# A change to a kernel

A Trainium2 kernel in raw Bass. Each change is traced through the code before it is run; then its result is given, and at the end why.

## The inputs

From the reference program:

~~~python
D_MODEL = 1024
BATCH = 1
SEQ = 1024
DEPTH = 1
DEC_BATCH = 8
DEC_SEQ = 4
PAST_LEN = 1024
PAGE_SIZE = 128
HEAD_DIM = 64
A_HEADS = 8
A_KV_HEADS = 2
A_GROUP = A_HEADS // A_KV_HEADS
IDX_HEADS = 8
IDX_DIM = 64
TOPK_MAX = 256
B_HEADS = 4
N_GROUPS = 3
DILATED_GROUPS = ((128, 1), (512, 4), (2048, 16))
MEM_TOKENS = 256
MEM_HEADS = 4
D_FF = ((8 * D_MODEL // 3 + 255) // 256) * 256
ROPE_THETA = 10000.0
RMS_EPS = 1e-6
BLOCK_Q = 128
A_Q = A_HEADS * HEAD_DIM
A_KV = A_KV_HEADS * HEAD_DIM
IDX_Q = IDX_HEADS * IDX_DIM
B_W = B_HEADS * HEAD_DIM
MEM_W = MEM_HEADS * HEAD_DIM
IN_SPLITS = (A_Q, A_KV, A_KV, IDX_Q, IDX_DIM, IDX_HEADS) + (B_W,) * (3 * N_GROUPS) + (D_MODEL, D_MODEL)
D_IN = sum(IN_SPLITS)
SPLIT_OFFSETS = tuple(int(c) for c in np.cumsum(IN_SPLITS)[:-1])
ATTN_SCALE = HEAD_DIM ** -0.5
IDX_SCALE = (IDX_HEADS * IDX_DIM) ** -0.5
kernel_name = "hybrid_dsa_dilated_gated_decoder_step"
~~~

The reference program's inputs, by name, type and shape:

~~~text
x_prompt: float32 [1, 1024, 1024]
x_sample: float32 [8, 4, 1024]
mem_prompt: float32 [1, 256, 1024]
cache_attn_kv: float32 [1, 80, 128, 2, 2, 64]
cache_idx_k: float32 [1, 80, 128, 64]
cache_win1_kv: float32 [1, 8, 128, 2, 4, 64]
cache_win2_kv: float32 [1, 8, 512, 2, 4, 64]
cache_win3_kv: float32 [1, 8, 1024, 2, 4, 64]
cache_mem_kv: float32 [1, 8, 256, 2, 4, 64]
page_table: int32 [8, 8]
g_mix: float32 [1, 1024]
w_in: float32 [1, 1024, 5704]
w_br_a: float32 [1, 512, 1024]
w_br_b: float32 [1, 256, 1024]
w_out: float32 [1, 1024, 1024]
g_mem: float32 [1, 1024]
w_mem_q: float32 [1, 1024, 256]
w_mem_kv: float32 [1, 1024, 512]
w_mem_o: float32 [1, 256, 1024]
g_ffn: float32 [1, 1024]
w_ffn_in: float32 [1, 1024, 5632]
w_ffn_out: float32 [1, 2816, 1024]
g_final: float32 [1024]
~~~

## The kernel

This version passes the check below. Parts that the changes do not touch are left out, as marked.

~~~python
import numpy as np
import concourse.bass as bass
from concourse import mybir
from contextlib import ExitStack
F32 = mybir.dt.float32
F32R = mybir.dt.float32r
I32 = mybir.dt.int32
ALU = mybir.AluOpType
ACT = mybir.ActivationFunctionType
AX = mybir.AxisListType.X
P = 128
D = 1024
KC = D // P
SEQ = 1024
NT = SEQ // P
DB, DS = 8, 4
NS = DB * DS
T = SEQ + NS
TILES = NT + 1
TP = TILES * P
THIRD = T // 3
PAST, PAGE = 1024, 128
NPG = PAST // PAGE
HD = 64
AH, AKV = 8, 2
IH = 8
BH = 4
GROUPS = ((128, 1), (512, 4), (2048, 16))
MEMT = 256
# ... lines 30 to 36 stand in the diff
C_QA, C_KA, C_VA, C_QI, C_KI, C_WI = 0, 512, 640, 768, 1280, 1344
C_B = 1352
C_GATE = 3656
# ... lines 40 to 47 stand in the diff
    PROJ += [(f"b{_g}0", C_B + ZB * _g, 384, 6), (f"b{_g}1", C_B + ZB * _g + 384, 384, 2)]
GATES = [("gate", C_GATE + 384 * m, min(384, D_IN - C_GATE - 384 * m), 0) for m in range(6)]
COLS = PROJ + GATES
RAW = 2
NIDX = 2
STEPS = [(n, i, None) for n in range(len(PROJ)) for i in range(TILES)]
for _n in range(len(PROJ), len(COLS)):
    STEPS += [(_n, m, third) for m in range(COLS[_n][2] // P) for third in range(3)]
FIRST_STEP = [min(s for s, st in enumerate(STEPS) if st[0] == n) for n in range(len(COLS))] + [len(STEPS)]
SEL_TILES = list(range(TOPK // P, NT))
PAIRS = [(i, hp) for i in reversed(SEL_TILES) for hp in range(IH // 2)]
PAIR_AT = {FIRST_STEP[NIDX] + 1 + p: p for p in range(len(PAIRS))}
SAMPLE_FROM = FIRST_STEP[NIDX] + 2 + len(PAIRS)
PAGES_AT = {SAMPLE_FROM + 2 * b: b for b in range(DB + 1)}
SUM_AT = SAMPLE_FROM + 2 * DB + 2
EARLY = 8
GATE_FROM = FIRST_STEP[len(PROJ)]
WIN_UNITS = [(g, b) for g in range(3) for b in (0, 2, 4, 6, 1, 3, 5, 7)]
# ... lines 66 to 68 left out
for _u in range(len(WIN_UNITS)):
    LOADS_AT.setdefault(GATE_FROM + 3 * _u // 2 - 4, []).append(_u)
NEW_AT, LOGITS_AT, PROBS_AT = GATE_FROM + 24, GATE_FROM + 37, GATE_FROM + 40
READ_AT = {}
for _u in range(len(WIN_UNITS)):
    READ_AT.setdefault(GATE_FROM + 41 + 6 * _u // len(WIN_UNITS), []).append(_u)
TURNS = [s for s in range(FIRST_STEP[NIDX]) if STEPS[s][0] or STEPS[s][1] in SEL_TILES]
SEL_OFF = {}
_o = 0
for _i in SEL_TILES:
    SEL_OFF[_i] = _o
    _o += (_i + 1) * P
SEL_OFF["s"] = _o
NKS = PAST + NS
SEL_COLS = _o + NKS
def constants():
# ... lines 85 to 90 left out
    cos, sin = np.cos(ang).astype(np.float32), np.sin(ang).astype(np.float32)
    rope = np.zeros((TP, 2 * HD), np.float32)
# ... lines 93 to 110 left out
    win[:, 0:P] = np.where(np.arange(P)[None] >= qt[:, None], 0.0, NEG)
    same = qb[:, None] == b[None]
    win[:, 384:416] = np.where(same & (t[None] <= qt[:, None]), 0.0, NEG)
    win[:, 416:448] = win[:, 448:480] = np.where(same & (t[None] == qt[:, None]), 0.0, NEG)
# ... lines 115 to 117 left out
def alloc(nc, ctx):
    def sb(name, shape, dt=F32):
        return ctx.enter_context(nc.sbuf_tensor(name, shape, dt))
# ... lines 121 to 123 left out
    def sem(name):
        handles.append(nc.alloc_semaphore(name))
        return handles[-1]
# ... lines 127 to 130 left out
    ctx.callback(retire)
    return sb, ps, sem
def project_and_select(nc, d, sel, spare):
# ... lines 134 to 141 stand in the diff
        x_in = sb("x_in", [P, 2, D])
        gain = sb("gain", [P, D])
        stat = sb("stat", [P, TILES, 3])
# ... lines 145 to 158 stand in the diff
        w_rows = sb("w_rows", [P, 2])
        qis_row = sb("qis_row", [P, 2, HD])
# ... lines 161 to 167 stand in the diff
        v_new = relu[0:3 * NS, 3, 768:1024]
        q_exp = gain[:, 0:768].rearrange("p (g h e) -> p g h e", g=3, h=BH)
        q_near_t = ki_t[:, 0:768].rearrange("p (g c r) -> p g c r", g=3, c=2)
        k_new_t = ki_t[:, 768:960].rearrange("p (g c r) -> p g c r", g=3, c=2)
        q_near_row = ki_t[:, 960:1152].rearrange("p (g e) -> p g e", g=3)
        win = flat_rope[:, 0:512]
# ... lines 174 to 182 stand in the diff
        pz = ps("pz", [P, 2, 512])
        pt = ps("pt", [P, 2, 512])
        big = ps("big", [P, 2, 1024])
# ... lines 186 to 200 left out
        s_pad = sem("s_pad")
        s_z = sem("s_z")
        s_zev = sem("s_zev")
        s_pool = sem("s_pool")
        s_rot = sem("s_rot")
        s_store = [sem(f"s_store{u}") for u in range(3)]
# ... lines 207 to 213 stand in the diff
        s_pages = sem("s_pages")
        s_row = sem("s_row")
        s_kpage = [sem(f"s_kpage{u}") for u in range(2)]
# ... lines 217 to 220 left out
        s_qst = sem("s_qst")
        s_qstev = sem("s_qstev")
        s_wsel = sem("s_wsel")
# ... lines 224 to 230 stand in the diff
        s_new = sem("s_new")
        s_mul = sem("s_mul")
        s_half = sem("s_half")
# ... lines 234 to 246 left out
        s_ptev = sem("s_ptev")
        s_clear = sem("s_clear")
        s_read = sem("s_read")
# ... lines 250 to 256 stand in the diff
            else:
                sp.wait_ge(s_kpt, b - 1)
# ... lines 259 to 261 left out
        def unit_rows(g, b):
            c = d["cache_win"][g][b]
            if g == 0:
                return c[0:P, :].unsqueeze(1)
# ... lines 266 to 272 stand in the diff
        def rows(i):
            return (i * P, NS if i == NT else P)
        def stores(s):
# ... lines 276 to 284 left out
            def add(dst, a, b):
                out.append((dst, z[0:r, u, a:b]))
            if kind == "qi" and samp:
                add(d["z_qi"][:, 0:256], 0, 256)
            if kind == "qki":
                add(d["new_idx_k_sample"] if samp else d["new_idx_k_prompt"][r0:r0 + r, :], 256, 320)
                if samp:
                    add(d["z_qi"][:, 256:512], 0, 256)
                    out.append((d["z_wi"], wi[0:NS, NT, :]))
# ... lines 294 to 316 left out
        stored, count = [], [0, 0, 0]
        for s in range(len(STEPS)):
            count[s % 3] += 16 * len(stores(s))
            stored.append(count[s % 3])
        stored_all = list(count)
        dots = [(i, 2 * hp + e) for i, hp in PAIRS for e in range(2)]
        with nc.Block() as block:
            @block.sync
            def _(sp):
# ... lines 326 to 338 left out
                def load_near(u):
                    g, b = WIN_UNITS[u]
                    if u == 0:
                        sp.wait_ge(s_ssum, 3)
                        sp.wait_ge(s_sdot, DB)
# ... lines 344 to 349 stand in the diff
                    if u >= 2:
                        sp.wait_ge(s_mul, u - 1)
# ... lines 352 to 354 left out
                def load_new():
# ... lines 356 to 362 left out
                    for g in range(3):
                        new = d["z_b"][g][SEQ:T, :]
# ... lines 365 to 367 left out
                def load_values(u):
                    g, b = WIN_UNITS[u]
                    if u == 2:
                        sp.wait_ge(s_mul, len(WIN_UNITS))
# ... lines 372 to 382 left out
                sp.dma_start(rope[:, :, :], d["rope"].rearrange("(i p) c -> p i c", p=P)).then_inc(s_const, 16)
                sp.dma_start(tri[:, :], d["tri_idx"]).then_inc(s_const, 16)
                sp.dma_start(new_idx[:, :], d["new_idx"]).then_inc(s_const, 16)
                sp.dma_start(row_sel[:, :, :], d["row_sel"].rearrange("p (a c) -> p a c", a=2)).then_inc(s_const, 16)
# ... lines 387 to 396 left out
                last = FIRST_STEP[NIDX] - 1
# ... lines 398 to 400 left out
                for u in range(2):
                    sp.dma_start(w_rows[:, u:u + 1], zw[u].unsqueeze(1)).then_inc(s_row, 16)
# ... lines 403 to 424 left out
            def _(act):
# ... lines 426 to 432 left out
                def norm_stat(i):
                    r0, r = rows(i)
                    act.wait_ge(s_x[i % 2], 16 * (i // 2 + 1))
                    act.activation(relu[0:r, i % 2, :], x_in[0:r, i % 2, :], ACT.Square, accum_out=stat[0:r, i, 0:1]).then_inc(s_ssq, 1)
# ... lines 437 to 440 left out
                def hi_norm(i):
                    r0, r = rows(i)
                    act.wait_ge(s_xt, i + 1)
                    for u in range(2):
                        a = act.activation(n_hi[:, 4 * u:4 * u + 4, r0:r0 + r], big[:, i % 2, 512 * u:512 * u + 512].rearrange("p (k c) -> p k c", c=P)[:, :, 0:r], ACT.Copy)
                    a.then_inc(s_nhi, 1)
                def evac(s):
# ... lines 448 to 452 left out
                    if third is not None:
                        act.activation(z[:, u, 0:THIRD], pz[:, s % 2, 0:THIRD], ACT.Sigmoid).then_inc(s_zev, 1)
# ... lines 455 to 461 stand in the diff
                    if s not in TURNS:
                        return
# ... lines 464 to 467 left out
                    if n == 0:
                        q0 = c0 - 2 * P
                        act.activation(qi_t[:, 0:2, q0:q0 + P], pt[:, q % 2, 0:256].rearrange("p (a c) -> p a c", a=2), ACT.Copy).then_inc(s_ztev, 1)
                    else:
                        if i in SEL_TILES:
                            q0 = c0 - 2 * P
                            act.activation(qi_t[:, 2:4, q0:q0 + P], pt[:, q % 2, 0:256].rearrange("p (a c) -> p a c", a=2), ACT.Copy)
                        act.activation(ki_t[:, c0:c0 + P], pt[:, q % 2, 256:384], ACT.Copy).then_inc(s_ztev, 1)
                def store(s):
# ... lines 477 to 481 left out
                    if COLS[n][0] == "qki":
                        act.wait_ge(s_wi, i + 1)
                    for dst, src in stores(s):
                        act.dma_start(dst, src).then_inc(s_store[s % 3], 16)
                def step(s):
                    n, i, _ = STEPS[s]
                    k = s - FIRST_STEP[n]
                    last = FIRST_STEP[n + 1] - FIRST_STEP[n] - 1
# ... lines 490 to 517 left out
                def relu_pair(p):
                    i, hp = PAIRS[p]
                    n = (i + 1) * P
                    for e in range(2):
                        j = 2 * p + e
                        act.wait_ge(s_dot, p + 1)
                        if j >= 4:
                            act.wait_ge(s_acc, j - 3)
                        act.activation(relu[:, j % 4, 0:n], big[:, e, 0:n], ACT.Relu).then_inc(s_relu, 1)
# ... lines 527 to 558 left out
                def relu_past(u):
                    act.wait_ge(s_sdot, 4 * u + 4)
                    act.wait_ge(s_acc, len(dots))
                    act.activation(srelu[:, u, 0:PAST], big[:, u, :], ACT.Relu).then_inc(s_srelu, 1)
                for s in range(FIRST_STEP[NIDX], len(STEPS)):
                    n, i, third = STEPS[s]
                    k = s - FIRST_STEP[n]
                    last = FIRST_STEP[n + 1] - FIRST_STEP[n] - 1
# ... lines 567 to 592 left out
                    if SUM_AT <= s < SUM_AT + 3:
# ... lines 594 to 596 left out
                        act.activation(sel[0:NS, o:o + THIRD], pt[0:NS, 1, 0:THIRD], ACT.Copy).then_inc(s_scs, 1)
# ... lines 598 to 604 left out
                act.wait_ge(s_read, len(WIN_UNITS))
# ... lines 606 to 614 left out
            def _(pool):
# ... lines 616 to 621 left out
                done = [0]
                def rotate(s):
                    n, i, _ = STEPS[s]
                    nh = COLS[n][3]
                    u = s % 3
# ... lines 627 to 649 stand in the diff
                for s in range(FIRST_STEP[len(PROJ)]):
                    n, i, _ = STEPS[s]
                    if i == 3:
# ... lines 653 to 656 left out
                def products(u):
                    g, b = WIN_UNITS[u]
# ... lines 659 to 674 left out
                for n in range(len(PROJ) + 1, len(COLS) + 1):
                    for j in range(2):
# ... lines 677 to 680 left out
                        if n == len(COLS) - 1 and j == 0:
                            pool.wait_ge(s_logit, len(WIN_UNITS))
                            pool.memset(flat_relu[:, 0:2368], 0.0).then_inc(s_clear, 1)
# ... lines 684 to 690 left out
            def _(dve):
                own = [0]
                def chain(ins):
                    own[0] += 1
                    ins.then_inc(s_dve, 1)
                    dve.wait_ge(s_dve, own[0])
# ... lines 697 to 700 left out
                def normed(i):
                    r0, r = rows(i)
                    dve.wait_ge(s_sqrt, i + 1)
                    chain(dve.reciprocal(stat[0:r, i, 0:1], stat[0:r, i, 1:2]))
                    dve.scalar_tensor_tensor(out=x_in[0:r, i % 2, :], in0=x_in[0:r, i % 2, :], scalar=stat[0:r, i, 0:1],
                                             in1=gain[0:r, :], op0=ALU.mult, op1=ALU.mult).then_inc(s_xn, 1)
                def lo_norm(i):
                    r0, r = rows(i)
                    dve.wait_ge(s_nhi, i + 1)
                    for u in range(2):
                        a = dve.tensor_tensor(n_lo[:, 4 * u:4 * u + 4, r0:r0 + r],
                                              big[:, i % 2, 512 * u:512 * u + 512].rearrange("p (k c) -> p k c", c=P)[:, :, 0:r],
                                              n_hi[:, 4 * u:4 * u + 4, r0:r0 + r].bitcast(F32), ALU.subtract)
# ... lines 714 to 719 left out
                for i in range(TILES):
                    lo_norm(i)
                    if i + 2 < TILES:
# ... lines 723 to 730 stand in the diff
                    acc = sel[:, SEL_OFF[i]:SEL_OFF[i] + n]
                    for e in range(2):
# ... lines 733 to 784 stand in the diff
                                      AX, ALU.add).then_inc(s_logit, 1)
                    if u == 6:
                        dve.wait_ge(s_new, 16 * 11)
# ... lines 788 to 791 left out
                for g in range(3):
                    c, w = P * g, WIN_KEYS[g]
                    dve.tensor_tensor_reduce(out=probs[:, c:c + w], in0=pt[:, 0, c:c + w], in1=win[:, c:c + w], scale=-ATT_SCALE, scalar=3.0e38,
                                             op0=ALU.add, op1=ALU.min, accum_out=st[:, 0, g:g + 1])
                    c = 384 + NS * g
                    t = dve.tensor_tensor_reduce(out=probs[:, c:c + NS], in0=pt[:, 0, c:c + NS], in1=win[:, c:c + NS], scale=-ATT_SCALE,
                                                 scalar=3.0e38, op0=ALU.add, op1=ALU.min, accum_out=st[:, 1, g:g + 1])
                chain(t)
                dve.tensor_tensor(st[:, 2, :], st[:, 0, :], st[:, 1, :], ALU.min).then_inc(s_soft, 1)
                dve.wait_ge(s_soft, 1)
                chain(dve.tensor_reduce(st[:, 7, 0:1], st[:, 2, :], AX, ALU.min))
                dve.tensor_tensor(st[:, 5, :], st[:, 7, 0:1].broadcast_to([P, 3]), st[:, 2, :], ALU.subtract).then_inc(s_diff, 1)
                dve.wait_ge(s_e, 1)
                chain(dve.tensor_tensor(st[:, 8, :], st[:, 3, :], st[:, 4, :], ALU.add))
                dve.wait_ge(s_w, 1)
                chain(dve.tensor_tensor(st[:, 9, :], st[:, 8, :], st[:, 6, :], ALU.mult))
                chain(dve.tensor_reduce(st[:, 7, 1:2], st[:, 9, :], AX, ALU.add))
                chain(dve.reciprocal(st[:, 7, 2:3], st[:, 7, 1:2]))
                chain(dve.tensor_scalar(st[:, 10, :], st[:, 6, :], st[:, 7, 2:3], None, ALU.mult))
# ... lines 811 to 817 left out
            def _(pe):
# ... lines 819 to 863 left out
                pe.wait_ge(s_pad, 1)
# ... lines 865 to 875 left out
                def dot_pair(p):
# ... lines 877 to 881 left out
                    for c in range(0, n, 512):
                        w = min(512, n - c)
                        for e in range(2):
                            lo = e * HD
# ... lines 886 to 944 left out
                def turn_logits():
                    pe.wait_ge(s_logit, len(WIN_UNITS))
# ... lines 947 to 1024 left out
def attend_window(nc, d, km_t, vm):
    ctx = ExitStack()
    with ctx:
        sb, ps, sem = alloc(nc, ctx)
# ... lines 1029 to 1078 left out
        with nc.Block() as block:
            @block.sync
            def _(sp):
# ... lines 1082 to 1094 left out
                for half, kept in enumerate((k_row, vm)):
                    for i in range(2):
                        sp.wait_ge(s_side, SIDE_OF[("z", i, half)])
                        sp.dma_start(d["new_mem_kv"][i * P:(i + 1) * P, 256 * half:256 * half + 256], kept[:, i, :]).then_inc(s_new, 16)
# ... lines 1099 to 1197 left out
            def _(pe):
# ... lines 1199 to 1205 left out
                def logits(j):
# ... lines 1207 to 1211 left out
                    for h in range(BH):
                        lo = (h % 2) * HD
# ... lines 1214 to 1276 left out
UNITS_TO = [sum(1 for u in UNITS if u[0] < i) for i in range(NT + 1)]
# ... lines 1278 to 1284 left out
def fill_aux():
# ... lines 1286 to 1288 left out
    first = [("k", 0, 0), ("k", 1, 0), ("q", 0, 0), ("q", 0, 1)]
# ... lines 1290 to 1307 left out
    for i in range(NT):
        done = UNITS_TO[i + 1] - 1 + (4 if i < NT - 1 else 3)
# ... lines 1310 to 1322 left out
def attend_sparse(nc, d, sel, oa, kv_pages, early):
    ctx = ExitStack()
    with ctx:
        sb, ps, sem = alloc(nc, ctx)
# ... lines 1327 to 1329 left out
        first = sb("first_a", [P, 2 * P])
# ... lines 1331 to 1389 left out
        with nc.Block() as block:
            @block.sync
            def _(sp):
# ... lines 1393 to 1411 left out
                sp.dma_start(early["ident"][:, :], d["ident"]).then_inc(s_early, 16)
                sp.dma_start(early["hmask"][:, :], d["head_mask"]).then_inc(s_early, 16)
                sp.dma_start(early["row_exp"][:, :, :], d["row_exp"].rearrange("r (u c) -> r u c", u=2)).then_inc(s_early, 16)
                sp.dma_start(early["q_row"][:, :, :], d["z_qa"].rearrange("r c -> (r c)").rearrange("(u p e) -> p u e", u=2, e=HD)).then_inc(s_early, 16)
                sp.dma_start(early["k_new"][:, :], new[:, 512:640]).then_inc(s_early, 16)
                sp.wait_ge(s_set, 1)
                sp.dma_start(early["v_new"][0:NS, :], new[:, 640:768]).then_inc(s_early, 16)
# ... lines 1419 to 1421 left out
            def _(act):
# ... lines 1423 to 1453 left out
                def exp(k):
# ... lines 1455 to 1458 left out
                    act.activation(e_t[:, k % NE, :], p_s[:, k % 2, :], ACT.Exp, scale=ATT_SCALE).then_inc(s_exp, 1)
# ... lines 1460 to 1516 left out
            def _(dve):
                def take(t):
# ... lines 1519 to 1534 left out
                    if kind == "q":
                        lo = q_st[HD:P, i % 3, 4 * c:4 * c + 4, :]
                        dve.tensor_tensor(lo, src[HD:P, :, :], lo.bitcast(F32), ALU.subtract).then_inc(s_tD, 1)
# ... lines 1538 to 1550 left out
                def row_max(i, h):
                    t = TILE[i]
                    n = (t + 1) * P
                    for c in range((t + 4) // 4):
# ... lines 1555 to 1559 left out
                        dve.tensor_tensor_reduce(out=unused[:, x % 2, 0:w], in0=p_m[:, x % 2, 0:w], in1=bias, scale=-1.0, scalar=3.0e38,
                                                 op0=ALU.add, op1=ALU.min, accum_out=out).then_inc(s_mxD, 1)
# ... lines 1562 to 1569 left out
                dve.tensor_copy(first[:, P:2 * P], cur[:, :]).then_inc(s_first, 1)
# ... lines 1571 to 1696 left out
def attend_sample_a(nc, d, sel, oa, ob, kv_pages, spare, early):
    ctx = ExitStack()
    with ctx:
        sb, ps, sem = alloc(nc, ctx)
        ident, hmask, row_exp, q_row, k_new, v_new, pages = (early[x] for x in ("ident", "hmask", "row_exp", "q_row", "k_new", "v_new", "pages"))
        cb = sb("cb", [P, 3, NT, OBW])
        low = sb("low", [P, NT, 2, BH])
# ... lines 1704 to 1734 left out
        s_pad = sem("b_pad")
# ... lines 1736 to 1758 left out
        with nc.Block() as block:
# ... lines 1760 to 1778 left out
            def _(act):
                act.activation(ob[0][:, :, SEQ:T], spare[:, 0:2 * NS].rearrange("p (c r) -> p c r", c=2), ACT.Copy).then_inc(s_obs, 1)
# ... lines 1781 to 1802 left out
                def exps(u):
                    act.wait_ge(s_sm, u + 1)
                    act.activation(probs[:, 0:NKS], probs[:, 0:NKS], ACT.Exp, scale=-1.0, bias=st[:, u, 0:1],
                                   accum_out=st[:, u, 1:2]).then_inc(s_exp, 1)
# ... lines 1807 to 1821 left out
                act.activation(oa[0][:, :, SEQ:T], p_n[:, 0:4 * NS].rearrange("p (a c) -> p a c", a=4), ACT.Copy).then_inc(s_ohi, 1)
            @block.gpsimd
            def _(pool):
                pool.memset(probs[:, NKS:9 * P], 0.0).then_inc(s_pad, 1)
# ... lines 1826 to 1836 left out
            def _(dve):
                own = [0]
                def chain(ins):
                    own[0] += 1
                    ins.then_inc(s_dv, 1)
                    dve.wait_ge(s_dv, own[0])
# ... lines 1843 to 1865 left out
                def soft(u):
# ... lines 1867 to 1871 left out
                    dve.tensor_reduce(st[:, u, 0:1], probs[:, 0:NKS], AX, ALU.min).then_inc(s_sm, 1)
# ... lines 1873 to 1906 left out
            def _(pe):
                pe.wait_ge(s_pad, 1)
# ... lines 1909 to 2003 left out
class InverseRoot:
# ... lines 2005 to 2027 left out
    def vector_mean(self, dve):
# ... lines 2029 to 2031 left out
        dve.tensor_scalar(self.st[0:NS, 0, NT:TILES], sums[0:NS, NT:TILES, 0], 1.0 / D, EPS, ALU.mult, ALU.add).then_inc(self.s_mean, 1)
    def vector_column(self, dve):
        dve.wait_ge(self.s_root, 1)
        dve.reciprocal(self.st[:, 2, 0:NT], self.st[:, 1, 0:NT])
        dve.reciprocal(self.st[0:NS, 2, NT:TILES], self.st[0:NS, 1, NT:TILES]).then_inc(self.s_col, 1)
    def scalar_root(self, act):
        act.wait_ge(self.s_mean, 1)
        act.activation(self.st[:, 1, 0:NT], self.st[:, 0, 0:NT], ACT.Sqrt)
        act.activation(self.st[0:NS, 1, NT:TILES], self.st[0:NS, 0, NT:TILES], ACT.Sqrt).then_inc(self.s_root, 1)
# ... lines 2041 to 2045 left out
def merge(nc, d, oa, ob, h_t, n, inv, w_first, gains):
    ctx = ExitStack()
    with ctx:
        sb, ps, sem = alloc(nc, ctx)
# ... lines 2050 to 2056 left out
        acc = inv
# ... lines 2058 to 2078 left out
        s_acc = sem("e_acc")
# ... lines 2080 to 2083 left out
        with nc.Block() as block:
            @block.sync
            def _(sp):
# ... lines 2087 to 2126 left out
                sp.wait_ge(s_xt, TILES)
# ... lines 2128 to 2133 left out
            def _(act):
# ... lines 2135 to 2146 left out
                for s, (m, t) in enumerate(steps):
# ... lines 2148 to 2152 left out
                    else:
# ... lines 2154 to 2156 left out
                        if m == KC:
                            act.activation(acc[:, t * THIRD:(t + 1) * THIRD], h, ACT.Square).then_inc(s_sq, 1)
                        else:
                            if q >= 6:
                                act.wait_ge(s_acc, q - 5)
# ... lines 2162 to 2165 left out
            def _(pool):
                for q in range(3, NBR):
                    t = q % 3
                    pool.wait_ge(s_sq, q + 1)
                    if q >= 6:
                        pool.wait_ge(s_acc, q - 5)
                    a = acc[:, t * THIRD:(t + 1) * THIRD]
                    pool.tensor_tensor(a, a, sq[:, t, :], ALU.add).then_inc(s_acc, 1)
# ... lines 2174 to 2249 left out
def attend_mem(nc, d, km_t, vm, h_t, n, inv_in, inv_out, w_first, w_first_r, gains, kept):
    ctx = ExitStack()
    with ctx:
        sb, ps, sem = alloc(nc, ctx)
# ... lines 2254 to 2259 left out
        om = [sb(f"om_{x}", [P, 2, T], F32R) for x in ("hi", "lo")]
# ... lines 2261 to 2275 left out
        acc = inv_out
# ... lines 2277 to 2287 left out
        s_pad = sem("f_pad")
# ... lines 2289 to 2310 left out
        s_max = sem("f_max")
# ... lines 2312 to 2325 left out
        s_acc = sem("f_acc")
# ... lines 2327 to 2332 left out
        root = InverseRoot("f_n", sem, inv_in, p_x, [p_t[:, 0, :], p_t[:, 1, :]], ones, ident, sb("root7", [P, 3, TILES]))
# ... lines 2334 to 2342 left out
        with nc.Block() as block:
# ... lines 2344 to 2362 left out
            def _(act):
# ... lines 2364 to 2369 left out
                def high(j):
                    x = slice(THIRDS[j] * THIRD, (THIRDS[j] + 1) * THIRD)
                    for k in range(KC):
                        if j == 0 and k == 4:
                            split_hi(1)
                        act.activation(n[0][:, k, x], h_t[:, k, x], ACT.Copy, scale=gains[:, 0, k:k + 1]).then_inc(s_hi, 1)
# ... lines 2376 to 2389 left out
                act.activation(probs_s[:, :], p_x[:, 256:512], ACT.Exp, scale=ATT_SCALE, bias=st[:, 1:2], accum_out=st[:, 2:3]).then_inc(s_se, 1)
# ... lines 2391 to 2407 left out
                for it in range(LAST):
# ... lines 2409 to 2415 left out
                    if 0 <= i < NT:
# ... lines 2417 to 2419 left out
                        for h in range(BH):
                            e = act.activation(probs[:, i % 2, h * 256:(h + 1) * 256], p_s[:, (i + 1) % 2 * 2 + h % 2, h // 2 * 256:h // 2 * 256 + 256], ACT.Exp,
                                               scale=ATT_SCALE, bias=top[:, i % 2, h:h + 1], accum_out=den[:, i % 4, h:h + 1])
# ... lines 2423 to 2437 left out
                for s, (m, t) in enumerate(outs):
# ... lines 2439 to 2441 left out
                    act.activation(n[0][:, m, x], h, ACT.Copy, scale=gains[:, 1, m:m + 1]).then_inc(s_nhi, 1)
                    if m == 0:
                        act.activation(acc[:, x], h, ACT.Square).then_inc(s_sq, 1)
                    elif (m, t) not in sums:
                        act.activation(kept[m - KC + KEPT][:, 0:wide[t]], h, ACT.Square).then_inc(s_sq, 1)
                    else:
                        c = sums[(m, t)]
                        if c >= 3:
                            act.wait_ge(s_acc, c - 2)
                        act.activation(sq[:, c % 3, 0:wide[t]], h, ACT.Square).then_inc(s_sq, 1)
            @block.gpsimd
            def _(pool):
                pool.memset(q_bd[:, :, :], 0.0).then_inc(s_pad, 1)
                pool.wait_ge(s_g, DB)
                pool.memset(probs_st[:, :, :], 0.0).then_inc(s_clear, 1)
                for s, (m, t) in enumerate(outs):
                    if (m, t) in sums:
                        c = sums[(m, t)]
                        pool.wait_ge(s_sq, s + 1)
                        if c:
                            pool.wait_ge(s_acc, c)
                        pool.tensor_tensor(acc[:, part[t]], acc[:, part[t]], sq[:, c % 3, 0:wide[t]], ALU.add).then_inc(s_acc, 1)
            @block.vector
            def _(dve):
# ... lines 2466 to 2469 left out
                def low(j):
# ... lines 2471 to 2489 left out
                dve.wait_ge(s_pad, 1)
# ... lines 2491 to 2516 left out
                for it in range(LAST):
# ... lines 2518 to 2533 left out
                    if i < NT:
# ... lines 2535 to 2537 left out
                        dve.tensor_reduce(rden[:, i % 2, :].rearrange("p (a c) -> p c a", a=2),
                                          p_s[:, (i + 1) % 2 * 2:(i + 1) % 2 * 2 + 2, :].rearrange("p a (c k) -> p a c k", c=2), AX, ALU.max).then_inc(s_max, 1)
                        dve.wait_ge(s_max, i + 1)
# ... lines 2541 to 2568 left out
            def _(pe):
# ... lines 2570 to 2643 left out
                for it in range(LAST):
                    i = it
                    if i < NT:
# ... lines 2647 to 2649 left out
                        for h in range(BH):
                            lo = h % 2 * HD
# ... lines 2652 to 2706 left out
HALF, QUART = T // 2, T // 4
# ... lines 2708 to 2782 left out
def feed_forward(nc, d, h_t, n, n_raw, inv, w_first, w_first_r, gains, products):
    ctx = ExitStack()
    with ctx:
        sb, ps, sem = alloc(nc, ctx)
# ... lines 2787 to 2841 left out
        def taken(f, name):
# ... lines 2843 to 2868 left out
        with nc.Block() as block:
# ... lines 2870 to 2944 left out
            def _(act):
                def high(f, name):
# ... lines 2947 to 2951 left out
                def high_mix(name):
                    at = 4 * RAW_ORDER.index(name)
                    for k in range(4):
                        act.wait_ge(s_traw, at + k + 1)
                        scale = gain(k) if name == "T1" else 1.0
# ... lines 2957 to 3023 left out
            def _(dve):
                def low(f, name):
# ... lines 3026 to 3243 left out
            def _(pe):
# ... lines 3245 to 3301 left out
                for c, (p, fs) in enumerate(CHUNKS):
# ... lines 3303 to 3307 left out
                    for u, f in enumerate(fs):
                        name, k, _ = g_strip(th, f)
                        b_hi, b_lo = strip(0, name, k), strip(1, name, k)
                        for x in range(CHAINS_TO[p], CHAINS_TO[p + 1]):
# ... lines 3312 to 3317 left out
                            for y, (a, b) in enumerate(((o_hi(c, w), b_hi), (o_hi(c, w), b_lo), (o_lo(c, w), b_hi))):
                                last = pe.matmul(p_c[:, out_bank(x), 0:QUART], a[:, cols], b[:, q * QUART:(q + 1) * QUART],
# ... lines 3320 to 3328 left out
def run_phases(nc, d):
    d["g_s"] = nc.dram_tensor("g_s", (DFF, T), F32).ap()
    with ExitStack() as outer:
        def on(stack, name, shape, dt=F32, side="left"):
            return stack.enter_context(nc.sbuf_tensor(name, shape, dt, side=side))
        with ExitStack() as mixers:
            with ExitStack() as choice:
                sel = on(choice, "sel", [P, SEL_COLS], side="right")
# ... lines 3337 to 3344 left out
                early = {x: on(choice, f"{x}_early", shape, side="right") for x, shape in
# ... lines 3346 to 3351 left out
            n_raw, n_lo = same_place(nc, outer, "n_t_lo", [P, KC, T], side="right")
# ... lines 3353 to 3403 left out
def kernel(**inputs):
# ... lines 3405 to 3409 left out
    arrays, a, o = {}, {}, {}
# ... lines 3411 to 3419 left out
~~~

## The check

Each version is built for the chip and then run in the instruction-level simulator with its race detector on. The run must end, and the outputs must be finite and agree with the reference within bounds. A version can fail by a data race, a semaphore race, a deadlock, NaN or inf, wrong values, a read of memory that it has not written, or a refusal by the build. The simulator fills memory that was never written with NaN and refuses most reads of bytes that still belong to an earlier tile.

## Change 1, to the kernel above

~~~diff
--- before.py
+++ after.py
@@ -30,7 +30,9 @@
 DFF = 2816
 FC = DFF // P
 TOPK = 256
-ROUNDS = TOPK // 8
+ROUNDS = 32
+BIT = [-1.0] + [float(1 << b) for b in range(30, -1, -1)]
+NEXT_BIT = [1 << b for b in range(30, -1, -1)] + [0]
 EPS = 1e-6
 ATT_SCALE = HD ** -0.5
 IDX_SCALE = (IH * HD) ** -0.5
@@ -40,8 +42,6 @@
 D_IN = 5704
 ZB = 768
 MASKED = -1.0e38
-PICKED = -3.0e38
-PICKED_BELOW = -2.0e38
 NEG = -1.0e30
 PROJ = [("qi", C_QI, 256, 4), ("qki", C_QI + 256, 328, 5), ("a0", 0, 384, 6), ("a1", 384, 384, 4)]
 for _g in range(3):
@@ -134,8 +134,8 @@
     ctx = ExitStack()
     with ctx:
         sb, ps, sem = alloc(nc, ctx)
-        n_all = [sb(f"n_{x}", [P, KC * T + TP - T], F32R) for x in ("hi", "lo")]
-        n_hi, n_lo = [x[:, 0:KC * T].rearrange("p (k t) -> p k t", t=T) for x in n_all]
+        n_all = sb("n_hilo", [P, 2 * KC * T + TP - T], F32R)
+        n_hi, n_lo = [n_all[:, x * KC * T:(x + 1) * KC * T].rearrange("p (k t) -> p k t", t=T) for x in range(2)]
         w_raw = sb("w_raw", [P, RAW, 4, 384])
         w_hi = sb("w_hi", [P, 2, KC, 384], F32R)
         w_lo = sb("w_lo", [P, 2, KC, 384], F32R)
@@ -145,14 +145,16 @@
         ident = sb("ident1", [P, P])
         rope = sb("rope", [P, TILES, 2 * HD])
         z = sb("z", [P, 3, 384])
-        rot = sb("rot", [P, 2, 384])
+        rot = sb("rot", [P, 384])
         tri = spare
         qi_t = sb("qi_t", [P, 4, (NT - 2) * P])
         ki_t = sb("ki_t", [P, TP])
         wi = sb("wi", [P, TILES, IH])
-        wi_s = sb("wi_s", [P, TILES, IH])
         relu = sb("relu", [P, 4, D])
-        m8 = sb("m8", [P, 3, 8])
+        n_ge = sb("n_ge", [P, 2, 3])
+        trial = sb("trial", [P, 2, 3], I32)
+        step_bits = sb("step_bits", [P, 2, 3], I32)
+        unread = [sb(f"unread_{x}", [P, w], mybir.dt.uint8) for x, w in enumerate((NKS, 7 * P))]
         pages = sb("pages", [1, DB * NPG], I32)
         new_idx = sb("new_idx", [NS, NS])
         row_sel = sb("row_sel", [P, 2, NS])
@@ -161,7 +163,7 @@
         qis_t = sb("qis_t", [HD, 2, P])
         ki_page = gain[:, :].rearrange("p (u j e) -> p u j e", u=2, j=NPG)
         kis_t = x_in[0:HD, :, :]
-        flat_relu, flat_qi, flat_rope, flat_rot = [x[:, :, :].rearrange("p a b -> p (a b)") for x in (relu, qi_t, rope, rot)]
+        flat_relu, flat_qi, flat_rope = [x[:, :, :].rearrange("p a b -> p (a b)") for x in (relu, qi_t, rope)]
         q_near = relu
         k_near = x_in
         k_new = relu[0:NS, 3, 0:3 * 256].rearrange("p (g c) -> p g c", g=3)
@@ -174,9 +176,11 @@
         probs = flat_rope[:, 512:1024]
         hmask = flat_rope[:, 1024:1024 + AKV + BH]
         st = flat_rope[:, 1032:1032 + 36].rearrange("p (a b) -> p a b", b=3)
-        probs_new = flat_rot[0:3 * NS, 0:P]
+        probs_new = rot[0:3 * NS, 0:P]
         spread = [flat_relu[:, 0:256], flat_relu[:, 256:1312], flat_relu[:, 1312:2368]]
         o_row = flat_rope[:, 512:768]
+        tied = flat_relu[:, 2112:2112 + NKS // 2].bitcast(mybir.dt.bfloat16)
+        ranks = flat_relu[:, 2640:2640 + NKS]
         logit_t = flat_qi[:, 2048:2048 + 3 * P].rearrange("p (g c) -> p g c", c=P)
         v_near = [flat_qi[:, 0:1024], flat_qi[:, 1024:2048], x_in[:, 0, :], x_in[:, 1, :]]
         srelu = relu[:, :, :].rearrange("p a b -> p (a b)")[:, 0:2 * NKS].rearrange("p (u c) -> p u c", u=2)
@@ -207,7 +211,6 @@
         s_zt = sem("s_zt")
         s_ztev = sem("s_ztev")
         s_wi = sem("s_wi")
-        s_wis = sem("s_wis")
         s_dot = sem("s_dot")
         s_relu = sem("s_relu")
         s_acc = sem("s_acc")
@@ -224,7 +227,10 @@
         s_ssum = sem("s_ssum")
         s_snew = sem("s_snew")
         s_scs = sem("s_scs")
-        s_max = sem("s_max")
+        s_count = sem("s_count")
+        s_bits = sem("s_bits")
+        s_trial = sem("s_trial")
+        s_tie = sem("s_tie")
         s_near = [sem(f"s_near{u}") for u in range(3)]
         s_knear = [sem(f"s_knear{u}") for u in range(2)]
         s_vnear = [sem(f"s_vnear{u}") for u in range(4)]
@@ -250,7 +256,6 @@
         s_orow = sem("s_orow")
         s_ocol = sem("s_ocol")
         s_spare = sem("s_spare")
-        s_rep = sem("s_rep")
         def load_pages(sp, b):
             if b < 2:
                 sp.wait_ge(s_xn, TILES)
@@ -266,7 +271,8 @@
             v = c.rearrange("(j r) c -> j r c", r=GROUPS[g][1])
             return v[:, 0:DS, :]
         def tokens(x, k, i):
-            return n_all[x][:, k * T + i * P:k * T + i * P + P]
+            first = (x * KC + k) * T + i * P
+            return n_all[:, first:first + P]
         def w_half(n, j):
             _, c0, nc_, _ = COLS[n]
             return d["w_in"][0, 4 * P * j:4 * P * (j + 1), c0:c0 + nc_].rearrange("(k p) c -> p k c", p=P)
@@ -344,6 +350,8 @@
                     if b == 0:
                         e = FIRST_STEP[4 + 2 * g] + NT
                         sp.wait_ge(s_store[e % 3], stored[e])
+                    if u == 2:
+                        sp.wait_ge(s_tie, len(SEL_TILES) + 1)
                     if u >= 3:
                         sp.wait_ge(s_logit, u - 2)
                     sp.dma_start(q_near[:, u % 3, :], d["z_qb"][g][b * DS:(b + 1) * DS, :].rearrange("t c -> (t c)").partition_broadcast(P)).then_inc(s_near[u % 3], 16)
@@ -455,7 +463,7 @@
                         return
                     w = COLS[n][2]
                     if COLS[n][0] == "qki":
-                        act.activation(wi[:, i, :], pz[:, s % 2, 320:328], ACT.Copy).then_inc(s_wi, 1)
+                        act.activation(wi[:, i, :], pz[:, s % 2, 320:328], ACT.Copy, scale=IDX_SCALE).then_inc(s_wi, 1)
                         w = 320
                     act.activation(z[:, u, 0:w], pz[:, s % 2, 0:w], ACT.Copy).then_inc(s_zev, 1)
                 def evac_t(s):
@@ -627,23 +635,26 @@
                     pool.wait_ge(s_zev, s + 1)
                     if s:
                         pool.wait_ge(s_rot, s)
-                    zh = z[:, u, 0:nh * HD].rearrange("p (h a e) -> p h a e", h=nh, a=2)
-                    a = rot[:, 0, 0:nh * HD].rearrange("p (h e) -> p h e", h=nh)
-                    b = rot[:, 1, 0:nh * HD].rearrange("p (h a e) -> p h a e", h=nh, a=2)
+                    whole = z[:, u, 0:nh * HD]
+                    zh = whole.rearrange("p (h a e) -> p h a e", h=nh, a=2)
+                    b = rot[:, 0:nh * HD].rearrange("p (h a e) -> p h a e", h=nh, a=2)
                     cos = rope[:, i, 0:HD].unsqueeze(1).broadcast_to([P, nh, HD])
                     nsin = rope[:, i, HD:HD + 32].unsqueeze(1).broadcast_to([P, nh, 32])
                     psin = rope[:, i, HD + 32:2 * HD].unsqueeze(1).broadcast_to([P, nh, 32])
-                    pool.tensor_tensor(a, z[:, u, 0:nh * HD].rearrange("p (h e) -> p h e", h=nh), cos, ALU.mult)
                     pool.tensor_tensor(b[:, :, 0, :], zh[:, :, 1, :], nsin, ALU.mult)
                     pool.tensor_tensor(b[:, :, 1, :], zh[:, :, 0, :], psin, ALU.mult).then_inc(s_pool, 1)
                     done[0] += 1
                     pool.wait_ge(s_pool, done[0])
-                    add = pool.tensor_tensor(z[:, u, 0:nh * HD], rot[:, 0, 0:nh * HD], rot[:, 1, 0:nh * HD], ALU.add)
+                    pool.tensor_tensor(whole.rearrange("p (h e) -> p h e", h=nh), whole.rearrange("p (h e) -> p h e", h=nh), cos, ALU.mult).then_inc(s_pool, 1)
+                    done[0] += 1
+                    pool.wait_ge(s_pool, done[0])
                     if COLS[n][0] == "qki":
-                        add = pool.tensor_tensor(z[:, u, 320:384], rot[:, 0, 256:320], rot[:, 1, 256:320], ALU.add)
+                        pool.tensor_tensor(z[:, u, 320:384], z[:, u, 256:320], rot[:, 256:320], ALU.add).then_inc(s_pool, 1)
+                        done[0] += 1
+                        pool.wait_ge(s_pool, done[0])
+                    add = pool.tensor_tensor(whole, whole, rot[:, 0:nh * HD], ALU.add)
                     add.then_inc(s_rot, 1)
-                pool.memset(n_all[0][:, KC * T:].bitcast(F32), 0.0)
-                pool.memset(n_all[1][:, KC * T:].bitcast(F32), 0.0).then_inc(s_pad, 1)
+                pool.memset(n_all[:, 2 * KC * T:].bitcast(F32), 0.0).then_inc(s_pad, 1)
                 split_lo(0, 0)
                 split_lo(0, 1)
                 pool.wait_ge(s_const, 16 * 4)
@@ -723,8 +734,6 @@
                         mean(i + 2)
                         normed(i + 2)
                 dve.wait_ge(s_wi, TILES)
-                dve.tensor_scalar(wi_s[:, :, :], wi[:, :, :], IDX_SCALE, None, ALU.mult).then_inc(s_wis, 1)
-                dve.wait_ge(s_wis, 1)
                 def weigh(p):
                     i, hp = PAIRS[p]
                     n = (i + 1) * P
@@ -733,52 +742,104 @@
                         j, h = 2 * p + e, 2 * hp + e
                         dve.wait_ge(s_relu, j + 1)
                         if h == 0:
-                            dve.tensor_scalar(acc, relu[:, j % 4, 0:n], wi_s[:, i, h:h + 1], None, ALU.mult).then_inc(s_acc, 1)
+                            dve.tensor_scalar(acc, relu[:, j % 4, 0:n], wi[:, i, h:h + 1], None, ALU.mult).then_inc(s_acc, 1)
                         else:
                             dve.wait_ge(s_acc, j)
-                            dve.scalar_tensor_tensor(out=acc, in0=relu[:, j % 4, 0:n], scalar=wi_s[:, i, h:h + 1], in1=acc,
+                            dve.scalar_tensor_tensor(out=acc, in0=relu[:, j % 4, 0:n], scalar=wi[:, i, h:h + 1], in1=acc,
                                                      op0=ALU.mult, op1=ALU.add).then_inc(s_acc, 1)
                     if hp == IH // 2 - 1:
                         diag = sel[:, SEL_OFF[i] + i * P:SEL_OFF[i] + (i + 1) * P]
                         dve.wait_ge(s_acc, 2 * p + 2)
                         chain(dve.tensor_tensor(diag, diag, tri[:, :], ALU.add))
-                taken = [0]
-                def best(group, rnd):
-                    arrays = [(NS, SEL_OFF["s"], NKS) if key == "s" else (P, SEL_OFF[key], (key + 1) * P) for key in group]
-                    for u, (r, o, n) in enumerate(arrays):
-                        if rnd:
-                            dve.wait_ge(s_rep, taken[0] - len(group) + 1 + u)
-                        dve.max(out=m8[0:r, u, :], in_=sel[0:r, o:o + n]).then_inc(s_max, 1)
-                    for u, (r, o, n) in enumerate(arrays):
-                        dve.wait_ge(s_max, taken[0] + u + 1)
-                        dve.match_replace(out=sel[0:r, o:o + n], in_to_replace=m8[0:r, u, :], in_values=sel[0:r, o:o + n],
-                                          imm_value=PICKED).then_inc(s_rep, 1)
-                    taken[0] += len(group)
-                    if rnd == ROUNDS - 1:
-                        dve.wait_ge(s_rep, taken[0])
-                        for r, o, n in arrays:
-                            dve.tensor_scalar(sel[0:r, o:o + n], sel[0:r, o:o + n], PICKED_BELOW, NEG, ALU.is_gt, ALU.mult)
+                counted, tested, tried, wrote = [0], [0], [0], [0, 0]
+                pending, kept = {}, []
+                def arrays(group):
+                    return [(u, NS, SEL_OFF["s"], NKS) if key == "s" else (u, P, SEL_OFF[key], (key + 1) * P) for u, key in enumerate(group)]
+                def count(lane, group):
+                    for u, r, o, n in arrays(group):
+                        if u == 0:
+                            dve.wait_ge(s_trial, tried[0])
+                        x = u % 2
+                        if wrote[x]:
+                            dve.wait_ge(s_count, wrote[x])
+                        dve.tensor_scalar(unread[x][0:r, 0:n], sel[0:r, o:o + n], trial[0:r, lane, u:u + 1].bitcast(F32), 0.0,
+                                          ALU.is_ge, ALU.add, accum_out=n_ge[0:r, lane, u:u + 1]).then_inc(s_count, 1)
+                        counted[0] += 1
+                        wrote[x] = counted[0]
+                    pending[lane] = counted[0]
+                def next_trial(lane, group, rnd):
+                    w = len(group)
+                    dve.wait_ge(s_count, pending[lane])
+                    tried[0] += 1
+                    dve.tensor_scalar(step_bits[:, lane, 0:w], n_ge[:, lane, 0:w], TOPK - 0.5, BIT[rnd], ALU.is_lt, ALU.mult).then_inc(s_bits, 1)
+                    tested[0] += 1
+                    dve.wait_ge(s_bits, tested[0])
+                    dve.scalar_tensor_tensor(out=trial[:, lane, 0:w], in0=step_bits[:, lane, 0:w], scalar=NEXT_BIT[rnd], in1=trial[:, lane, 0:w],
+                                             op0=ALU.bitwise_xor, op1=ALU.bitwise_xor).then_inc(s_trial, 1)
+                def begin(lane):
+                    tried[0] += 1
+                    dve.memset(trial[:, lane, :], 0).then_inc(s_trial, 1)
+                def keep_best(lane, group):
+                    for u, r, o, n in arrays(group):
+                        x = sel[0:r, o:o + n]
+                        edge = trial[0:r, lane, u:u + 1].bitcast(F32)
+                        tie, rank = tied[0:r, 0:n], ranks[0:r, 0:n]
+                        dve.wait_ge(s_trial, tried[0])
+                        dve.wait_ge(s_tie, len(kept))
+                        dve.wait_ge(s_count, counted[0])
+                        dve.tensor_scalar(unread[0][0:r, 0:n], x, edge, 0.0, ALU.is_gt, ALU.add, accum_out=n_ge[0:r, lane, u:u + 1]).then_inc(s_count, 1)
+                        counted[0] += 1
+                        wrote[0] = counted[0]
+                        dve.tensor_scalar(tie, x, edge, None, ALU.is_equal).then_inc(s_bits, 1)
+                        tested[0] += 1
+                        dve.wait_ge(s_bits, tested[0])
+                        dve.wait_ge(s_count, counted[0])
+                        chain(dve.tensor_tensor_scan(out=rank, data0=tie, data1=tie, initial=n_ge[0:r, lane, u:u + 1], op0=ALU.add, op1=ALU.bypass))
+                        dve.tensor_scalar(x, x, edge, NEG, ALU.is_lt, ALU.mult)
+                        chain(dve.scalar_tensor_tensor(out=rank, in0=rank, scalar=TOPK + 0.5, in1=tie, op0=ALU.is_gt, op1=ALU.mult))
+                        dve.scalar_tensor_tensor(out=x, in0=rank, scalar=NEG, in1=x, op0=ALU.mult, op1=ALU.min).then_inc(s_tie, 1)
+                        kept.append(u)
                 dve.wait_ge(s_const, 16 * 4)
                 for p in range(EARLY):
                     weigh(p)
                 dve.wait_ge(s_row, 64)
                 for u in range(2):
-                    last = dve.tensor_scalar(row_sel[:, u, :], row_sel[:, u, :], w_rows[:, u:u + 1], IDX_SCALE, ALU.mult, ALU.mult)
+                    last = dve.tensor_scalar(row_sel[:, u, :], row_sel[:, u, :], w_rows[:, u:u + 1], None, ALU.mult)
                 last.then_inc(s_wsel, 1)
+                high, middle, low = (7, 6), (5, 4), (3, 2, "s")
+                early = len(PAIRS) - EARLY
+                chain(dve.memset(n_ge[:, :, :], 0.0))
+                begin(0)
                 for p in range(EARLY, len(PAIRS)):
+                    count(0, high)
                     weigh(p)
-                    best((7, 6), p - EARLY)
-                for rnd in range(len(PAIRS) - EARLY, ROUNDS):
-                    best((7, 6), rnd)
-                for rnd in range(ROUNDS):
-                    best((5, 4), rnd)
+                    next_trial(0, high, p - EARLY)
+                begin(1)
+                for rnd in range(early, ROUNDS):
+                    count(0, high)
+                    if rnd > early:
+                        next_trial(1, middle, rnd - early - 1)
+                    count(1, middle)
+                    next_trial(0, high, rnd)
+                next_trial(1, middle, ROUNDS - early - 1)
+                keep_best(0, high)
+                begin(0)
                 dve.wait_ge(s_scs, 3)
                 new = sel[0:NS, SEL_OFF["s"] + PAST:SEL_OFF["s"] + NKS]
                 chain(dve.tensor_tensor(new, new, new_idx[:, :], ALU.add))
-                for rnd in range(ROUNDS - len(WIN_UNITS)):
-                    best(("s", 3, 2), rnd)
+                for rnd in range(ROUNDS - early, ROUNDS):
+                    count(1, middle)
+                    if rnd > ROUNDS - early:
+                        next_trial(0, low, rnd - (ROUNDS - early) - 1)
+                    count(0, low)
+                    next_trial(1, middle, rnd)
+                next_trial(0, low, early - 1)
+                keep_best(1, middle)
+                for rnd in range(early, ROUNDS):
+                    count(0, low)
+                    next_trial(0, low, rnd)
+                keep_best(0, low)
                 for u, (g, b) in enumerate(WIN_UNITS):
-                    best(("s", 3, 2), ROUNDS - len(WIN_UNITS) + u)
                     w = WIN_KEYS[g]
                     dve.wait_ge(s_quart, u + 1)
                     dve.tensor_reduce(logit_t[0:w, g, b * 16:b * 16 + 16], q_near[0:w, u % 3, :].rearrange("p (r e) -> p r e", e=HD)[:, :, 0:16],
~~~

### Trace

1. Hunks in order.
 - Constants: `ROUNDS` stays 32 (256 // 8 before). `BIT` and `NEXT_BIT` are added, the two PICKED constants go.
 - `n_all`: two F32R tensors become one, with one 96-column pad.
 - `rot` loses a plane. `wi_s` and `m8` go. `n_ge`, `trial`, `step_bits` and two uint8 `unread` arrive.
 - `flat_rot` goes. `tied` and `ranks` are views of `relu`.
 - Semaphores: `s_wis`, `s_max`, `s_rep` go. `s_count`, `s_bits`, `s_trial`, `s_tie` come.
 - `tokens` is reindexed. SP waits on `s_tie` at u == 2. The ACT copy of `wi` carries IDX_SCALE.
 - `rotate` works in place. The pad memset is single.
 - DVE: `best` is replaced by a bit search, the `row_sel` factor is dropped, and the rounds are rescheduled.

2. `n_all`. T = 1056 and TP - T = 96. For x=1, k=7, i=8: first = 15*1056+1024 = 16864, end 16992 = 2*8*1056+96. In bounds, and the tail is the memset pad. For x=0, k=7, i=8 the last 96 columns were pad; now they are `n_lo` k=0, tokens 0..95. Could those be unwritten? They belong to `lo_norm(0)`, and PE's tile 0 step (step 0) needs low tile 0 before tile 8 at step 8. PE's waits are left out, but MATMULs keep program order. The columns are only rows 32..127 of the sample tile; `rows` limits that tile to NS = 32. Finite, unused values.

3. `wi`. ACT writes `wi[:, i, :]` with `scale=IDX_SCALE` and increments `s_wi`; DVE waits `s_wi >= TILES` and `weigh` reads `wi`. `z_wi` is stored from `wi`, so it is scaled already, and the `row_sel` product no longer multiplies by IDX_SCALE. Each path scales once.

4. `rotate`. The `b` products read `z` and write `rot`; the second increments `s_pool`. After that wait `z *= cos` in place, inc, wait. For qki, `z[320:384] = z[256:320] + rot[256:320]`, inc, wait, then `whole` (0:320) is updated. So the copy reads cos-scaled but not yet summed values, as it must. Does the first `b` product finish before `z` changes? The GPSIMD queue is strict FIFO per core, and each core keeps its own 16 partitions. The halves of `rot` match the old plane 1. The next call waits `s_rot >= s` before overwriting `rot`. `done` counts each added increment.

5. Search arithmetic. Round 0 has trial 0.0. If count >= 256, step = 0 and trial becomes 0x40000000. Otherwise step = -1 and trial = 0 ^ -1 ^ 2^30 = 0xBFFFFFFF, the complement form, in which setting key bits still raises the float. Round 1: BIT[1] = 2^30 is flipped back if the count is short, and 2^29 is tried. Round 31: BIT = 1, NEXT_BIT = 0. Both lists hold 32 entries. Could a NaN pattern be kept? On the positive side one is tried only after 256 scores have reached at least 1.7e38, which they do not. On the negative side key 0x00800000 is -FLT_MAX, below -1e38, so all entries (at least 384) count and nothing lower is tried. The products are 0, -1 or a power of two, exact in fp32 and int32. The Trainium skill says bitwise operations on the vector engine pass raw bits, immediates included, so the XOR is exact with the integer `NEXT_BIT`.

6. Waits of the search. EARLY = 8 and 24 pairs give early = 16. `begin(0)` makes tried 1; `count(0, high)` waits `s_trial >= 1`, and tiles 7 and 6 were finished by pairs 0..7 with `chain` on the diagonal. It increments `s_count` to 2, pending[0] = 2; `next_trial` waits 2, raises `s_bits` to 1, waits, then `s_trial` to 2. Middle trip, rnd 17: count lane 0, `next_trial(1, middle, 0)`, count lane 1, `next_trial(0, high, 17)`. After rnd 31 middle has rounds 0..14, and `next_trial(1, middle, 15)` follows. The second loop gives middle 16..31 and low 0..14, then 15; the last loop gives low 16..31. Every lane gets 32 rounds.

7. Widths and initial bytes. `unread[0]` is 1056 wide: users 1024, 768, 512 and the sample's 1056. `unread[1]` is 896: users 896, 640, 384. WAW there waits `wrote[x]`. In lane 0, column 2, rows 32..127 of `n_ge` are never counted; `next_trial` reads all 128 rows. Uninitialised? No: `chain(dve.memset(n_ge[:, :, :], 0.0))` covers them, and `begin` clears all three trial columns.

8. `keep_best`. It waits for trial, prior tie and counts. The strict count lands in `n_ge`, `tie` is waited through `s_bits`, and the scan starts from the strict count. Rank at a tie includes itself, so rank > 256.5 drops exactly the surplus, first occurrences kept. `x` becomes (x < edge)*NEG; the rank product is chained after it, and the DVE queue is FIFO with a held or drained pipe between, so the final `min` sees both. The result is 0 or NEG, as `best` left it. The reading of `bypass` as passing the first result is assumed; the pages do not spell it out. Pointer scalars are fp32 views, and `tie` is bf16 holding 0 or 1. `begin(0)` after it rewrites `trial`; the last `edge` reader precedes a chained instruction.

9. Overlap in `relu`. `srelu` is 0:2112, `tied` 2112:2640, `ranks` 2640:3696 of 4096. `weigh` has consumed every relu slot first, through `s_relu`. `q_near` slots 0 and 1 end at 2048; slot 2 is 2048:3072 and collides. Closed by `sp.wait_ge(s_tie, len(SEL_TILES) + 1)`: 7, and kept totals 2+2+3 = 7. `k_new` begins at 3072 and collides with `ranks`; `load_new` is also an SP issue, at GATE_FROM+4, while u=2 loads at GATE_FROM-1, so SP has already passed that wait. `v_new` starts at 3840, clear. The pool memset of 0:2368 waits for all `s_logit`, after selection.

10. Does the SP wait deadlock? GATE_FROM = 90, SUM_AT = 18+2+24+16+2 = 62. DVE's selection needs `s_scs` 3 and `s_row` 64, fed by steps before 89. Nothing it waits on needs `load_near(2)`. SP blocks until tie 7, then proceeds; `s_quart` waits come after `keep_best(0, low)`.

11. Space. Removed: 384 + 1536 + 288 + 96 = 2304 bytes. Added: 1056 + 896 + 72 = 2024. Smaller, small rounding aside. Remaining users of removed names in left-out lines cannot be seen.

12. Weighing. No printed line yields a fault. The riskiest new access is `tied`/`ranks` inside `relu` against SP's `q_near` slot 2, closed by the `s_tie` wait of 7. The remaining doubt is instruction acceptance: uint8 output with an accumulator, a scan with `bypass`, and integer immediates. The forecast is a pass.

Verdict before the run: it passes the check (chance of passing: 82 in 100).

### Result

The version passed the check. It also gave the right result on a Trainium2 chip.

## Why change 1 passed

A near version failed with a data race:

~~~text
RaceCondition: Single-core race (core 0)
WRITE(unread) without proper synchronization with prior op WRITE(unread) which is DVE instruction #68, but this WRITE is only synchronized with DVE instructions through #67.
Prior Instruction I-3524 : DVE TensorScalarPtr wait:S[s_trial]>=1 out=[dt.uint8@unread_set:[[1056, 128], [1, 1024]], dt.float32@n_ge_set:[[6, 128], [1, 1]]] in=[dt.float32@sel_set+3200:[[5280, 128], [1, 1024]], dt.float32@trial_set:[[6, 128], [1, 1]], 0] op0=AluOpType.is_ge reverse0=False op1=AluOpType.add reverse1=False apply_transpose=False is_tensor_scalar_addr=False is_scalar_tensor_tensor=False is_tensor_tensor_scan=False negate_second_output=False  update:S[s_count]++1
[cut]
~~~

From that version to this one (the hunks that bear on the fault; 10 others are left out):

~~~diff
--- before.py
+++ after.py
@@ -151,10 +151,9 @@
         ki_t = sb("ki_t", [P, TP])
         wi = sb("wi", [P, TILES, IH])
-        wi_s = sb("wi_s", [P, TILES, IH])
         relu = sb("relu", [P, 4, D])
         n_ge = sb("n_ge", [P, 2, 3])
         trial = sb("trial", [P, 2, 3], I32)
         step_bits = sb("step_bits", [P, 2, 3], I32)
-        unread = sb("unread", [P, NKS], mybir.dt.uint8)
+        unread = [sb(f"unread_{x}", [P, w], mybir.dt.uint8) for x, w in enumerate((NKS, 7 * P))]
         pages = sb("pages", [1, DB * NPG], I32)
         new_idx = sb("new_idx", [NS, NS])
@@ -754,14 +752,19 @@
                         dve.wait_ge(s_acc, 2 * p + 2)
                         chain(dve.tensor_tensor(diag, diag, tri[:, :], ALU.add))
-                counted, tried = [0], [0]
-                pending = {}
+                counted, tested, tried, wrote = [0], [0], [0], [0, 0]
+                pending, kept = {}, []
                 def arrays(group):
                     return [(u, NS, SEL_OFF["s"], NKS) if key == "s" else (u, P, SEL_OFF[key], (key + 1) * P) for u, key in enumerate(group)]
                 def count(lane, group):
                     for u, r, o, n in arrays(group):
+                        if u == 0:
+                            dve.wait_ge(s_trial, tried[0])
+                        x = u % 2
+                        if wrote[x]:
+                            dve.wait_ge(s_count, wrote[x])
+                        dve.tensor_scalar(unread[x][0:r, 0:n], sel[0:r, o:o + n], trial[0:r, lane, u:u + 1].bitcast(F32), 0.0,
+                                          ALU.is_ge, ALU.add, accum_out=n_ge[0:r, lane, u:u + 1]).then_inc(s_count, 1)
                         counted[0] += 1
-                        dve.wait_ge(s_trial, tried[0] if lane in pending else 1)
-                        dve.tensor_scalar(unread[0:r, 0:n], sel[0:r, o:o + n], trial[0:r, lane, u:u + 1].bitcast(F32), 0.0,
-                                          ALU.is_ge, ALU.add, accum_out=n_ge[0:r, lane, u:u + 1]).then_inc(s_count, 1)
+                        wrote[x] = counted[0]
                     pending[lane] = counted[0]
                 def next_trial(lane, group, rnd):
@@ -782,11 +786,18 @@
                         tie, rank = tied[0:r, 0:n], ranks[0:r, 0:n]
                         dve.wait_ge(s_trial, tried[0])
-                        dve.tensor_scalar(unread[0:r, 0:n], x, edge, 0.0, ALU.is_gt, ALU.add,
-                                          accum_out=n_ge[0:r, lane, u:u + 1])
-                        chain(dve.tensor_scalar(tie, x, edge, None, ALU.is_equal))
-                        dve.tensor_tensor_scan(out=rank, data0=tie, data1=tie, initial=n_ge[0:r, lane, u:u + 1], op0=ALU.add, op1=ALU.bypass)
-                        chain(dve.tensor_scalar(x, x, edge, NEG, ALU.is_lt, ALU.mult))
+                        dve.wait_ge(s_tie, len(kept))
+                        dve.wait_ge(s_count, counted[0])
+                        dve.tensor_scalar(unread[0][0:r, 0:n], x, edge, 0.0, ALU.is_gt, ALU.add, accum_out=n_ge[0:r, lane, u:u + 1]).then_inc(s_count, 1)
+                        counted[0] += 1
+                        wrote[0] = counted[0]
+                        dve.tensor_scalar(tie, x, edge, None, ALU.is_equal).then_inc(s_bits, 1)
+                        tested[0] += 1
+                        dve.wait_ge(s_bits, tested[0])
+                        dve.wait_ge(s_count, counted[0])
+                        chain(dve.tensor_tensor_scan(out=rank, data0=tie, data1=tie, initial=n_ge[0:r, lane, u:u + 1], op0=ALU.add, op1=ALU.bypass))
+                        dve.tensor_scalar(x, x, edge, NEG, ALU.is_lt, ALU.mult)
                         chain(dve.scalar_tensor_tensor(out=rank, in0=rank, scalar=TOPK + 0.5, in1=tie, op0=ALU.is_gt, op1=ALU.mult))
-                        chain(dve.scalar_tensor_tensor(out=x, in0=rank, scalar=NEG, in1=x, op0=ALU.mult, op1=ALU.min))
+                        dve.scalar_tensor_tensor(out=x, in0=rank, scalar=NEG, in1=x, op0=ALU.mult, op1=ALU.min).then_inc(s_tie, 1)
+                        kept.append(u)
                 dve.wait_ge(s_const, 16 * 4)
                 for p in range(EARLY):
~~~

The most fragile spot is the scratch output that `count` must write and nobody reads. Back-to-back `count` instructions are independent, so only explicit waits or drains order their writes.

In the near version both wrote the single `unread`. The message names the prior write: width 1024 at `sel_set+3200`, which is tile 7 (`SEL_OFF[7]` = 3200), waiting `s_trial>=1`. The second write is cut; likely it is tile 6's count, the next in `high = (7, 6)`. Its only wait was `dve.wait_ge(s_trial, tried[0] if lane in pending else 1)`, which says nothing of the first count, so it was "only synchronized with DVE instructions through #67".

The rule comes from the message: a same-engine overwrite on VectorE needs a wait or an explicit drain covering the earlier write. Here `x = u % 2` picks one of two buffers, and `dve.wait_ge(s_count, wrote[x])` covers that buffer's last write. `keep_best` always uses `unread[0]` and first does `dve.wait_ge(s_count, counted[0])`; it then records `wrote[0]`.

The repair also adds `tested`, the count for the waits on `s_bits`; the body of the near version's `next_trial` is not printed, so how it waited there cannot be judged.

The trace in hindsight. Step 7 decided it with "WAW there waits `wrote[x]`", and step 8 added the count wait in `keep_best`. Step 12 ranked `tied`/`ranks` first; the near run points at `unread`.

Step 7 is false in "users 1024, 768, 512 and the sample's 1056": `keep_best` also writes 896, 640 and 384 columns into `unread[0]`.

Step 8 is false in "a held or drained pipe between": all operands start in one quadrant, so the model gives no hold, and the skill warns that DRAIN does not make a read-after-write safe. The chained wait on the intervening rank product closes it.

The pass and chip run settle `bypass`, the uint8 outputs and the integer immediates for this case. Step 2's PE order and step 10's no-deadlock claim rested partly on left-out lines.

To carry over. When a vector-engine search writes a throwaway output beside its accumulator, check that each reuse of that buffer waits on a count covering its previous write, including uses from other helpers.
